# A change to a kernel

A Trainium2 kernel in Tile. Each change is traced through the code before it is run; then its result is given, and at the end why.

## The reference

~~~python
import numpy as np
def setup_inputs():
    batch, m, k, h, n = 16, 512, 768, 3072, 768
    return {
        "x": np.random.randn(batch, m, k).astype(np.float32),
        "w1": np.random.randn(k, h).astype(np.float32),
        "b1": np.random.randn(h).astype(np.float32),
        "w2": np.random.randn(h, n).astype(np.float32),
    }
def reference(x: np.ndarray, w1: np.ndarray, b1: np.ndarray,
              w2: np.ndarray) -> np.ndarray:
    y = np.matmul(x, w1) + b1
    y = np.maximum(y, 0)
    return np.matmul(y, w2).astype(np.float32)
import numpy as _np_drawn
_drawn = setup_inputs
def setup_inputs():
    _np_drawn.random.seed(7499854)
    return _drawn()
~~~

## The kernel

This version passes the check below.

~~~python
from contextlib import ExitStack
import concourse.bass as bass
import concourse.tile as tile
from concourse import bass_utils, mybir
from concourse._compat import with_exitstack
from concourse.masks import make_identity
FP32 = mybir.dt.float32
BF16 = mybir.dt.bfloat16
@with_exitstack
def kernel_body(
    ctx: ExitStack,
    tc: tile.TileContext,
    x: bass.AP,
    w1: bass.AP,
    b1: bass.AP,
    w2: bass.AP,
    out: bass.AP,
):
    nc = tc.nc
    P = 128
    xf = x.flatten_outer_dims()
    of = out.flatten_outer_dims()
    M, K = xf.shape
    K2, H = w1.shape
    H2, N = w2.shape
    assert K2 == K and H2 == H
    KS = K // P
    HS = H // P
    M_BLK = 512
    MSUB = M_BLK // P
    NBLK = M // M_BLK
    NF = 384
    NH = N // NF
    const_pool = ctx.enter_context(tc.tile_pool(name="const", bufs=1))
    w1_sb = const_pool.tile([P, KS, H], BF16)
    w2_sb = const_pool.tile([P, HS, N], BF16)
    b1_sb = const_pool.tile([P, HS], FP32)
    ident = const_pool.tile([P, P], BF16)
    make_identity(nc, ident)
    xload_pool = ctx.enter_context(tc.tile_pool(name="xload", bufs=8))
    xt_pool = ctx.enter_context(tc.tile_pool(name="xt", bufs=3))
    yt_pool = ctx.enter_context(tc.tile_pool(name="yt", bufs=2))
    osb_pool = ctx.enter_context(tc.tile_pool(name="osb", bufs=6))
    tr_psum = ctx.enter_context(tc.tile_pool(name="trps", bufs=2, space=bass.MemoryType.PSUM))
    mm1_psum = ctx.enter_context(tc.tile_pool(name="mm1ps", bufs=2, space=bass.MemoryType.PSUM))
    mm2_psum = ctx.enter_context(tc.tile_pool(name="mm2ps", bufs=4, space=bass.MemoryType.PSUM))
    w1r = w1.rearrange("(ko ki) h -> ki ko h", ki=P)
    def load_xblock(blk):
        m0 = blk * M_BLK
        xls = []
        for ms in range(MSUB):
            xl = xload_pool.tile([P, K], BF16, name="xl")
            nc.gpsimd.dma_start(
                out=xl, in_=xf[m0 + ms * P: m0 + (ms + 1) * P, :])
            xls.append(xl)
        return xls
    def transpose_xblock(xls):
        xt = xt_pool.tile([P, KS, M_BLK], BF16, name="xt")
        for ms in range(MSUB):
            trp = tr_psum.tile([P, KS, P], BF16, name="trp")
            for k in range(KS):
                nc.tensor.transpose(trp[:, k, :],
                                    xls[ms][:, k * P:(k + 1) * P], ident)
            nc.vector.tensor_copy(out=xt[:, :, ms * P:(ms + 1) * P], in_=trp)
        return xt
    def load_w1(ht0, ht1):
        for ht in range(ht0, ht1):
            nc.gpsimd.dma_start(out=w1_sb[:, :, ht * P:(ht + 1) * P],
                                in_=w1r[:, :, ht * P:(ht + 1) * P])
    def load_w2(h0, h1):
        for h in range(h0, h1):
            nc.gpsimd.dma_start(out=w2_sb[:, h, :],
                                in_=w2[h * P:(h + 1) * P, :])
    def mm1(xt):
        yt = yt_pool.tile([P, HS, M_BLK], BF16, name="yt")
        for ht in range(HS):
            ps = mm1_psum.tile([P, M_BLK], FP32, name="mm1p")
            for k in range(KS):
                nc.tensor.matmul(ps,
                                 lhsT=w1_sb[:, k, ht * P:(ht + 1) * P],
                                 rhs=xt[:, k, :],
                                 start=(k == 0), stop=(k == KS - 1))
            nc.scalar.activation(out=yt[:, ht, :], in_=ps,
                                 func=mybir.ActivationFunctionType.Relu,
                                 bias=b1_sb[:, ht:ht + 1])
        return yt
    def mm2(blk, yt):
        m0 = blk * M_BLK
        for ms in range(MSUB):
            osb = osb_pool.tile([P, N], FP32, name="osb")
            pss = [mm2_psum.tile([P, NF], FP32, tag="mm2", name="mm2p")
                   for _ in range(NH)]
            for h in range(HS):
                for j in range(NH):
                    nc.tensor.matmul(pss[j],
                                     lhsT=yt[:, h, ms * P:(ms + 1) * P],
                                     rhs=w2_sb[:, h, j * NF:(j + 1) * NF],
                                     start=(h == 0), stop=(h == HS - 1))
            for j in range(NH):
                nc.vector.tensor_copy(out=osb[:, j * NF:(j + 1) * NF],
                                      in_=pss[j])
            nc.sync.dma_start(out=of[m0 + ms * P: m0 + (ms + 1) * P, :],
                              in_=osb)
    xls0 = load_xblock(0)
    nc.sync.dma_start(out=b1_sb, in_=b1.rearrange("(t p) -> p t", p=P))
    load_w1(0, 6)
    xls1 = load_xblock(1)
    load_w1(6, HS)
    load_w2(0, HS)
    xls_next = [xls0, xls1]
    for blk in range(NBLK):
        xls = xls_next.pop(0)
        xt = transpose_xblock(xls)
        if blk + 2 < NBLK:
            xls_next.append(load_xblock(blk + 2))
        yt = mm1(xt)
        mm2(blk, yt)
_INS = ['x', 'w1', 'b1', 'w2']
_OUTS = [((16, 512, 768), 'float32')]
def kernel(**inputs):
    import numpy as _np
    import concourse.bacc as _bacc
    import concourse.tile as _tile
    from concourse import mybir as _mybir
    from concourse.bass_utils import run_bass_kernel_spmd as _run
    nc = _bacc.Bacc("TRN2", target_bir_lowering=False, num_devices=1)
    arrays, args = {}, []
    for name in _INS:
        a = _np.ascontiguousarray(inputs[name])
        if a.dtype.kind in "iu":
            a = a.astype(_np.int64)
        arrays[f"in_{name}_dram"] = a
        args.append(nc.dram_tensor(f"in_{name}_dram", a.shape, _mybir.dt.from_np(a.dtype), kind="ExternalInput").ap())
    for i, (shape, dtype) in enumerate(_OUTS):
        dt = _mybir.dt.from_np(_np.dtype(dtype))
        args.append(nc.dram_tensor(f"out_{i}_dram", shape, dt, kind="ExternalOutput").ap())
    with _tile.TileContext(nc) as tc:
        kernel_body(tc, *args)
    r = _run(nc, [arrays], core_ids=[0])
    got = tuple(r.results[0][f"out_{i}_dram"] for i in range(len(_OUTS)))
    return got[0]
~~~

## The check

Each version is built for the chip and then run in the instruction-level simulator with its race detector on. The run must end, and the outputs must be finite and agree with the reference within bounds. A version can fail by a data race, a semaphore race, a deadlock, NaN or inf, wrong values, a read of memory that it has not written, or a refusal by the build. The simulator fills memory that was never written with NaN and refuses most reads of bytes that still belong to an earlier tile. Tile gives a tile its slot at its first write; tiles of one tag take their slots in the order in which the code first writes them, while other ready work may be reordered; a deadlock over slots is found when the kernel is built. The race detector takes semaphore waits and drains, with what follows from them, as order. Queue order serves between TensorE's matmuls and transposes, except in the row-tile case below; on another engine it does not order a compute instruction's write after an earlier compute instruction's read, whatever the distance. It also counts as data races, when nothing orders them, two engines on one PSUM bank and 32-partition quadrant, reads included; two matmuls from different row tiles of one tiling mode into one bank and quadrant; and two Pool instructions in which different Q7 cores both read or both write the same 16 partitions, the cores being counted from each operand's start partition. A wait on an engine's compute instruction covers its earlier compute instructions. Most reads of SBUF or PSUM bytes last written under another tensor's name are refused, padding included.

## Change 1, to the kernel above

~~~diff
--- before.py
+++ after.py
@@ -5,7 +5,434 @@
 from concourse._compat import with_exitstack
 from concourse.masks import make_identity
 FP32 = mybir.dt.float32
+FP16 = mybir.dt.float16
 BF16 = mybir.dt.bfloat16
+I32 = mybir.dt.int32
+ALU = mybir.AluOpType
+ACTF = mybir.ActivationFunctionType
+AX = mybir.AxisListType
+PSUM = bass.MemoryType.PSUM
+P = 128
+YS = 1.0 / 16.0
+X_HI, W1_HI, W2_HI, B_HI = 10.0, 12.0, 4096.0, 60000.0
+X_LO, W1_LO, W2_LO = 0.125, 0.125, 2.0 ** -6
+def general_path(ctx, tc, xf, w1, b1, w2, of):
+    nc = tc.nc
+    M, K = xf.shape
+    H, N = w2.shape
+    KS, HS, MB = K // P, H // P, 512
+    NF = N // 2
+    const = ctx.enter_context(tc.tile_pool(name="gconst", bufs=1))
+    w1_sb = const.tile([P, KS, H], BF16, name="gw1")
+    w2_sb = const.tile([P, HS, N], BF16, name="gw2")
+    b1_sb = const.tile([P, HS], FP32, name="gb1")
+    ident = const.tile([P, P], BF16, name="gident")
+    make_identity(nc, ident)
+    nc.sync.dma_start(out=b1_sb, in_=b1.rearrange("(t p) -> p t", p=P))
+    nc.gpsimd.dma_start(out=w1_sb, in_=w1.rearrange("(t p) h -> p t h", p=P))
+    nc.gpsimd.dma_start(out=w2_sb, in_=w2.rearrange("(t p) n -> p t n", p=P))
+    xl_pool = ctx.enter_context(tc.tile_pool(name="gxl", bufs=2))
+    xt_pool = ctx.enter_context(tc.tile_pool(name="gxt", bufs=2))
+    yt_pool = ctx.enter_context(tc.tile_pool(name="gyt", bufs=2))
+    o_pool = ctx.enter_context(tc.tile_pool(name="go", bufs=4))
+    ps_t = ctx.enter_context(tc.tile_pool(name="gpt", bufs=2, space=PSUM))
+    ps_1 = ctx.enter_context(tc.tile_pool(name="gp1", bufs=2, space=PSUM))
+    ps_2 = ctx.enter_context(tc.tile_pool(name="gp2", bufs=4, space=PSUM))
+    for m0 in range(0, M, MB):
+        xt = xt_pool.tile([P, KS, MB], BF16, name="gxt")
+        for r in range(0, MB, P):
+            xl = xl_pool.tile([P, K], BF16, name="gxl")
+            nc.gpsimd.dma_start(out=xl, in_=xf[m0 + r:m0 + r + P, :])
+            pt = ps_t.tile([P, KS, P], BF16, name="gpt")
+            for k in range(KS):
+                nc.tensor.transpose(pt[:, k, :], xl[:, k * P:(k + 1) * P], ident)
+            nc.vector.tensor_copy(out=xt[:, :, r:r + P], in_=pt)
+        yt = yt_pool.tile([P, HS, MB], BF16, name="gyt")
+        for h in range(HS):
+            ps = ps_1.tile([P, MB], FP32, name="gp1")
+            for k in range(KS):
+                nc.tensor.matmul(ps, lhsT=w1_sb[:, k, h * P:(h + 1) * P],
+                                 rhs=xt[:, k, :], start=(k == 0), stop=(k == KS - 1))
+            nc.scalar.activation(out=yt[:, h, :], in_=ps, func=ACTF.Relu,
+                                 bias=b1_sb[:, h:h + 1])
+        for r in range(0, MB, P):
+            o = o_pool.tile([P, N], FP32, name="go")
+            for j in range(2):
+                ps = ps_2.tile([P, NF], FP32, name="gp2")
+                for h in range(HS):
+                    nc.tensor.matmul(ps, lhsT=yt[:, h, r:r + P],
+                                     rhs=w2_sb[:, h, j * NF:(j + 1) * NF],
+                                     start=(h == 0), stop=(h == HS - 1))
+                nc.vector.tensor_copy(out=o[:, j * NF:(j + 1) * NF], in_=ps)
+            nc.sync.dma_start(out=of[m0 + r:m0 + r + P, :], in_=o)
+class Strassen:
+    B11, B21, B12, B22, T2, T3, T4 = range(7)
+    T1 = B12
+    A11, A12, A22, A21, S1, S2, S4 = range(7)
+    S3 = A21
+    NCH, TP, MH = 2, 6, 512
+    def __init__(self, ctx, tc, xf, w1, b1, w2, of):
+        self.tc, self.nc = tc, tc.nc
+        self.xf, self.w1, self.b1, self.w2, self.of = xf, w1, b1, w2, of
+        self.M, self.K = xf.shape
+        self.H, self.N = w2.shape
+        self.NH = self.N // 2
+        self.NSB = self.M // (2 * self.MH)
+        self.NIT = self.NCH * self.NSB
+        assert self.K == 6 * P and self.H == self.NCH * 2 * self.TP * P
+        def pool(name, bufs, **kw):
+            return ctx.enter_context(tc.tile_pool(name=name, bufs=bufs, **kw))
+        self.const = pool("const", 1)
+        self.wpool = pool("w", 1)
+        self.xnat_pool = pool("xnat", 2)
+        self.xt_pool = pool("xt", 2)
+        self.xs_pool = pool("xs", 2)
+        self.y_pool = pool("y", self.TP + 3)
+        self.s_pool = pool("s", 2)
+        self.o_pool = pool("o", 2)
+        self.pa = pool("pa", 3, space=PSUM)
+        self.pb = pool("pb", 2, space=PSUM)
+        self.pc = pool("pc", 3, space=PSUM)
+        self.w1s = [None] * self.TP
+        self.w2s = [None] * self.TP
+        self.x = {}
+        self.y = {}
+        self.nstat = 0
+    def constants(self):
+        nc = self.nc
+        HS = self.H // P
+        self.ident = self.const.tile([P, P], FP16, name="ident")
+        make_identity(nc, self.ident)
+        self.b1_sb = self.const.tile([P, HS], FP32, name="b1_sb")
+        nc.sync.dma_start(out=self.b1_sb, in_=self.b1.rearrange("(t p) -> p t", p=P))
+        self.b1y = self.const.tile([P, HS], FP32, name="b1y")
+        nc.vector.tensor_scalar(out=self.b1y, in0=self.b1_sb, scalar1=YS, scalar2=None,
+                                op0=ALU.mult)
+        self.xstat = self.const.tile([P, self.M // P], FP32, name="xstat")
+        self.w1stat = self.const.tile([P, self.NCH * self.TP], FP32, name="w1stat")
+        self.w2stat = self.const.tile([P, self.NCH * self.TP], FP32, name="w2stat")
+    def load_w1(self, c, t):
+        nc = self.nc
+        w = self.wpool.tile([P, 7, 3, P], FP16, name=f"w1s{t}")
+        self.w1s[t] = w
+        w1r = self.w1.rearrange("(k p) h -> p k h", p=P)
+        for half in range(2):
+            h0 = ((2 * c + half) * self.TP + t) * P
+            nc.gpsimd.dma_start(
+                out=w[:, 2 * half:2 * half + 2].rearrange("p a k h -> p (a k) h"),
+                in_=w1r[:, :, h0:h0 + P])
+    def load_w2(self, c, t):
+        nc = self.nc
+        w = self.wpool.tile([P, 7, self.NH], FP16, name=f"w2s{t}")
+        self.w2s[t] = w
+        for half in range(2):
+            h0 = ((2 * c + half) * self.TP + t) * P
+            nc.gpsimd.dma_start(
+                out=w[:, half:half + 3:2, :],
+                in_=self.w2[h0:h0 + P, :].rearrange("p (a n) -> p a n", a=2))
+    def sums_w(self, w):
+        nc = self.nc
+        for o, i, j in ((self.T3, self.B22, self.B12), (self.T1, self.B12, self.B11),
+                        (self.T2, self.B22, self.T1), (self.T4, self.B21, self.T2)):
+            nc.vector.tensor_tensor(out=w[:, o], in0=w[:, i], in1=w[:, j],
+                                    op=ALU.subtract)
+    def stat_w(self, stat, c, t, w):
+        free = "p a k h -> p (a k h)" if len(w.shape) == 4 else "p a n -> p (a n)"
+        i = c * self.TP + t
+        self.nc.vector.tensor_reduce(out=stat[:, i:i + 1], in_=w[:, 0:4].rearrange(free),
+                                     axis=AX.X, op=ALU.max, apply_absolute_value=True)
+    def load_x(self, it):
+        nc = self.nc
+        m0 = (it % self.NSB) * 2 * self.MH
+        self.xnat = []
+        for half in range(2):
+            xn = self.xnat_pool.tile([P, 4, self.K], FP16, name="xn")
+            r = self.xf[m0 + half * self.MH:m0 + (half + 1) * self.MH, :]
+            nc.gpsimd.dma_start(out=xn, in_=r.rearrange("(s p) k -> p s k", p=P))
+            self.xnat.append(xn)
+    def alloc_x(self, it):
+        xt = self.xt_pool.tile([P, 6, 2 * self.MH], FP16, name="xt")
+        xs = self.xs_pool.tile([P, 4, 3, self.MH], FP16, name="xs")
+        self.x[it] = (xt, xs)
+    def transpose_x_dma(self, it, half):
+        xt, _ = self.x[it]
+        for s in range(4):
+            c0 = half * self.MH + s * P
+            self.nc.sync.dma_start_transpose(out=xt[:, :, c0:c0 + P],
+                                             in_=self.xnat[half][:, s, :])
+    def transpose_x_pe(self, it):
+        nc = self.nc
+        xt, _ = self.x[it]
+        for half in range(2):
+            for s in range(4):
+                pt = self.pa.tile([P, 6, P], FP16, name="a")
+                for k in range(6):
+                    nc.tensor.transpose(pt[:, k, :],
+                                        self.xnat[half][:, s, k * P:(k + 1) * P], self.ident)
+                c0 = half * self.MH + s * P
+                if s % 2:
+                    nc.scalar.copy(out=xt[:, :, c0:c0 + P], in_=pt)
+                else:
+                    nc.vector.tensor_copy(out=xt[:, :, c0:c0 + P], in_=pt)
+    def stat_x(self, it, half, s):
+        i = (it * 2 + half) * 4 + s
+        self.nc.vector.tensor_reduce(out=self.xstat[:, i:i + 1],
+                                     in_=self.xnat[half][:, s, :], axis=AX.X, op=ALU.max,
+                                     apply_absolute_value=True)
+    def sums_x(self, it, which):
+        nc = self.nc
+        xt, xs = self.x[it]
+        a11, a12 = xt[:, 0:3, 0:self.MH], xt[:, 3:6, 0:self.MH]
+        a21, a22 = xt[:, 0:3, self.MH:], xt[:, 3:6, self.MH:]
+        o, i, j, op = (
+            (xs[:, 0], a21, a22, ALU.add),
+            (xs[:, 1], xs[:, 0], a11, ALU.subtract),
+            (xs[:, 2], a11, a21, ALU.subtract),
+            (xs[:, 3], a12, xs[:, 1], ALU.subtract))[which]
+        nc.vector.tensor_tensor(out=o, in0=i, in1=j, op=op)
+    def first(self, it, t):
+        nc = self.nc
+        c = it // self.NSB
+        xt, xs = self.x[it]
+        w = self.w1s[t]
+        MH = self.MH
+        g = {}
+        h1, h2 = (2 * c * self.TP + t), ((2 * c + 1) * self.TP + t)
+        bias1, bias2 = self.b1y[:, h1:h1 + 1], self.b1y[:, h2:h2 + 1]
+        y = self.y_pool.tile([P, 7, MH], FP16, name=f"y_{it}_{t}", tag="y")
+        self.y[it, t] = y
+        def mm(ps, rhs, slot, start):
+            for k in range(3):
+                nc.tensor.matmul(ps, lhsT=w[:, slot, k, :], rhs=rhs[:, k, :],
+                                 start=(start and k == 0), stop=(k == 2),
+                                 skip_group_check=True)
+        def p1():
+            g["a"] = self.pa.tile([P, MH], FP32, name="a")
+            mm(g["a"], xt[:, 0:3, 0:MH], self.B11, True)
+            g["s1"] = self.s_pool.tile([P, MH], FP32, name="s1", bufs=1)
+            nc.scalar.activation(out=g["s1"], in_=g["a"], func=ACTF.Identity,
+                                 bias=bias1, scale=YS)
+        def p2():
+            g["b"] = self.pb.tile([P, MH], FP32, name="b")
+            mm(g["b"], xt[:, 3:6, 0:MH], self.B21, True)
+            nc.vector.scalar_tensor_tensor(out=y[:, self.A11], in0=g["b"], scalar=YS,
+                                           in1=g["s1"], op0=ALU.mult, op1=ALU.add)
+        def p6():
+            mm(g["a"], xs[:, 1], self.T2, False)
+            g["s2"] = self.s_pool.tile([P, MH], FP32, name="s2")
+            nc.scalar.activation(out=g["s2"], in_=g["a"], func=ACTF.Identity,
+                                 bias=bias2, scale=YS)
+        def p5():
+            g["c"] = self.pc.tile([P, MH], FP32, name="c")
+            mm(g["c"], xs[:, 0], self.T1, True)
+            g["s5"] = self.s_pool.tile([P, MH], FP32, name="s5", bufs=1)
+            nc.scalar.activation(out=g["s5"], in_=g["c"], func=ACTF.Identity,
+                                 bias=bias2, scale=YS)
+        def p7():
+            mm(g["a"], xs[:, 2], self.T3, False)
+            nc.vector.scalar_tensor_tensor(out=y[:, self.A22], in0=g["a"], scalar=YS,
+                                           in1=g["s5"], op0=ALU.mult, op1=ALU.add)
+        def p3():
+            mm(g["c"], xs[:, 3], self.B22, False)
+            nc.vector.scalar_tensor_tensor(out=y[:, self.A12], in0=g["c"], scalar=YS,
+                                           in1=g["s2"], op0=ALU.mult, op1=ALU.add)
+            nc.vector.tensor_scalar(out=y[:, 0:3], in0=y[:, 0:3], scalar1=0.0,
+                                    scalar2=None, op0=ALU.max)
+        def p4():
+            mm(g["a"], xt[:, 3:6, MH:], self.T4, False)
+            nc.scalar.activation(out=y[:, self.A21], in_=g["a"], func=ACTF.Relu,
+                                 bias=bias1, scale=YS)
+            tt = nc.vector.tensor_tensor
+            tt(out=y[:, self.S1], in0=y[:, self.A21], in1=y[:, self.A22], op=ALU.add)
+            tt(out=y[:, self.S3], in0=y[:, self.A11], in1=y[:, self.A21], op=ALU.subtract)
+            tt(out=y[:, self.S2], in0=y[:, self.S1], in1=y[:, self.A11], op=ALU.subtract)
+            tt(out=y[:, self.S4], in0=y[:, self.A12], in1=y[:, self.S2], op=ALU.subtract)
+        return [p1, p2, p6, p5, p7, p3, p4]
+    def second(self, it, j):
+        nc = self.nc
+        c, sb = divmod(it, self.NSB)
+        NH = self.NH
+        ys = [self.y[it, t] for t in range(self.TP)]
+        ws = list(self.w2s)
+        g = {}
+        inv = 1.0 / YS
+        def mm(ps, op, slot, start):
+            for t in range(self.TP):
+                nc.tensor.matmul(ps, lhsT=ys[t][:, op, j * P:(j + 1) * P],
+                                 rhs=ws[t][:, slot, :], start=(start and t == 0),
+                                 stop=(t == self.TP - 1), skip_group_check=True)
+        def copy(name, ps):
+            g[name] = self.s_pool.tile([P, self.MH], FP32, name=name,
+                                       bufs=2 if name == "s2" else 1)
+            nc.scalar.activation(out=g[name][:, 0:NH], in_=ps, func=ACTF.Copy, scale=inv)
+        def add(o, ps, s):
+            nc.vector.scalar_tensor_tensor(out=o, in0=ps, scalar=inv, in1=g[s][:, 0:NH],
+                                           op0=ALU.mult, op1=ALU.add)
+        def store(o, half):
+            r = sb * 2 * self.MH + half * self.MH + j * P
+            if c == 0:
+                nc.sync.dma_start(out=self.of[r:r + P, :], in_=o)
+            else:
+                nc.gpsimd.dma_start(out=self.of[r:r + P, :], in_=o, accum_op=ALU.add)
+        def p1():
+            g["a"] = self.pa.tile([P, self.MH], FP32, name="a")[:, 0:NH]
+            mm(g["a"], self.A11, self.B11, True)
+            copy("s1", g["a"])
+        def p2():
+            g["b"] = self.pb.tile([P, self.MH], FP32, name="b")[:, 0:NH]
+            mm(g["b"], self.A12, self.B21, True)
+            g["o1"] = self.o_pool.tile([P, self.N], FP32, name="o1")
+            add(g["o1"][:, 0:NH], g["b"], "s1")
+        def p6():
+            mm(g["a"], self.S2, self.T2, False)
+            copy("s2", g["a"])
+        def p5():
+            g["c"] = self.pc.tile([P, self.MH], FP32, name="c")[:, 0:NH]
+            mm(g["c"], self.S1, self.T1, True)
+            copy("s5", g["c"])
+        def p7():
+            mm(g["a"], self.S3, self.T3, False)
+            g["o2"] = self.o_pool.tile([P, self.N], FP32, name="o2")
+            add(g["o2"][:, NH:], g["a"], "s5")
+        def p3():
+            mm(g["c"], self.S4, self.B22, False)
+            add(g["o1"][:, NH:], g["c"], "s2")
+            store(g["o1"], 0)
+        def p4():
+            mm(g["a"], self.A22, self.T4, False)
+            nc.scalar.activation(out=g["o2"][:, 0:NH], in_=g["a"], func=ACTF.Copy,
+                                 scale=inv)
+            store(g["o2"], 1)
+        return [p1, p2, p6, p5, p7, p3, p4]
+    def out_of_range(self):
+        nc = self.nc
+        viol = self.const.tile([P, 7], FP32, name="viol")
+        ext = self.const.tile([P, 7], FP32, name="ext")
+        col = 0
+        for stat, hi, lo in ((self.xstat, X_HI, X_LO), (self.w1stat, W1_HI, W1_LO),
+                             (self.w2stat, W2_HI, W2_LO)):
+            for op, lim, cmp in ((ALU.max, hi, ALU.is_gt), (ALU.min, lo, ALU.is_lt)):
+                e = ext[:, col:col + 1]
+                nc.vector.tensor_reduce(out=e, in_=stat, axis=AX.X, op=op)
+                nc.vector.tensor_scalar(out=viol[:, col:col + 1], in0=e, scalar1=lim,
+                                        scalar2=None, op0=cmp)
+                col += 1
+        e = ext[:, col:col + 1]
+        nc.vector.tensor_reduce(out=e, in_=self.b1_sb, axis=AX.X, op=ALU.max,
+                                apply_absolute_value=True)
+        nc.vector.tensor_scalar(out=viol[:, col:col + 1], in0=e, scalar1=B_HI,
+                                scalar2=None, op0=ALU.is_gt)
+        ones = self.const.tile([P, 1], FP16, name="ones")
+        nc.vector.memset(ones, 1.0)
+        v16 = self.const.tile([P, 7], FP16, name="v16")
+        nc.vector.tensor_copy(out=v16, in_=viol)
+        ps = self.pb.tile([P, self.MH], FP32, name="b")
+        nc.tensor.matmul(ps[0:1, 0:7], lhsT=ones, rhs=v16, start=True, stop=True)
+        tot = self.const.tile([1, 1], FP32, name="tot")
+        nc.vector.tensor_reduce(out=tot, in_=ps[0:1, 0:7], axis=AX.X, op=ALU.add)
+        flag = self.const.tile([1, 1], I32, name="flag")
+        nc.vector.tensor_copy(out=flag, in_=tot)
+        return nc.values_load(flag[0:1, 0:1], min_val=0, max_val=7 * P,
+                              skip_runtime_bounds_check_because="a count of at most 7 * 128")
+    def run(self):
+        TP, NSB, NIT = self.TP, self.NSB, self.NIT
+        self.constants()
+        self.load_w1(0, 0)
+        self.load_x(0)
+        for t in range(1, TP):
+            self.load_w1(0, t)
+        self.alloc_x(0)
+        self.transpose_x_pe(0)
+        self.sums_w(self.w1s[0])
+        for i in range(4):
+            self.sums_x(0, i)
+        for half in range(2):
+            for s in range(4):
+                self.stat_x(0, half, s)
+        self.load_x(1)
+        for t in range(TP):
+            self.load_w2(0, t)
+        groups = []
+        def m1(it, t):
+            groups.append(("m1", it, t))
+        for t in range(TP):
+            m1(0, t)
+        for it in range(NIT):
+            if it + 1 < NIT:
+                m1(it + 1, 0)
+                m1(it + 1, 1)
+            for j in range(4):
+                groups.append(("m2", it, j))
+            if it + 1 < NIT:
+                for t in range(2, TP):
+                    m1(it + 1, t)
+        order = sorted((7 * n + 2 * i, n, i) for n in range(len(groups)) for i in range(7))
+        steps = {}
+        self.bad = None
+        for _, n, i in order:
+            kind, it, q = groups[n]
+            if i == 0:
+                self.before(kind, it, q)
+                steps[n] = (self.first if kind == "m1" else self.second)(it, q)
+            steps[n][i]()
+            self.after(kind, it, q, i)
+            if i == 6:
+                del steps[n]
+    def before(self, kind, it, q):
+        if kind == "m1" and it == 0 and q >= 1:
+            self.sums_w(self.w1s[q])
+        if kind == "m1" and it == self.NSB and q in (0, 1):
+            pass
+    def after(self, kind, it, q, i):
+        TP, NSB, NIT = self.TP, self.NSB, self.NIT
+        if kind == "m1" and it >= 1 and q == 0 and i == 0 and it + 1 < NIT:
+            self.load_x(it + 1)
+        if kind == "m2" and it + 2 < NIT:
+            if q == 0 and i == 1:
+                self.alloc_x(it + 2)
+                self.transpose_x_dma(it + 2, 0)
+            if q == 0 and i == 4:
+                self.transpose_x_dma(it + 2, 1)
+            if q in (1, 2) and it + 2 < NSB and i in (0, 2, 3, 5):
+                self.stat_x(it + 2, q - 1, (0, 2, 3, 5).index(i))
+            if q == 2 and i in (1, 4):
+                self.sums_x(it + 2, i // 4)
+            if q == 3 and i in (1, 4):
+                self.sums_x(it + 2, 2 + i // 4)
+        if kind == "m1" and it == 0:
+            if q == 1 and i == 0:
+                self.alloc_x(1)
+                self.transpose_x_dma(1, 0)
+                self.transpose_x_dma(1, 1)
+            if q == 3 and i in (1, 2, 4, 6):
+                self.stat_x(1, 0, (1, 2, 4, 6).index(i))
+            if q == 4 and i in (1, 2, 4, 6):
+                self.stat_x(1, 1, (1, 2, 4, 6).index(i))
+            if q == 5 and i in (0, 2, 4, 6):
+                self.sums_x(1, i // 2)
+        if kind == "m1" and it == 1 and q in (0, 1) and i in (1, 3, 5):
+            self.sums_w(self.w2s[3 * q + i // 2])
+        if kind == "m2" and it in (1, NSB + 1) and i in (1, 4):
+            k = q * 2 + i // 4
+            if k < TP:
+                self.stat_w(self.w1stat, it // NSB, k, self.w1s[k])
+        if kind == "m2" and it in (2, NSB + 2) and i in (1, 4):
+            k = q * 2 + i // 4
+            if k < TP:
+                self.stat_w(self.w2stat, it // NSB, k, self.w2s[k])
+        if kind == "m1" and it == NSB - 1 and i == 6:
+            self.load_w1(1, q)
+        if kind == "m2" and it == NSB - 2 and q == 3 and i in (2, 5):
+            self.sums_w(self.w1s[i // 3])
+        if kind == "m2" and it == NSB - 1 and i == 3:
+            self.sums_w(self.w1s[2 + q])
+        if kind == "m2" and it == NSB - 1 and q == 3 and i == 6:
+            for t in range(TP):
+                self.load_w2(1, t)
+        if kind == "m1" and it == NSB + 1 and q in (0, 1) and i in (1, 3, 5):
+            self.sums_w(self.w2s[3 * q + i // 2])
+        if kind == "m2" and it == NSB + 3 and q == 3 and i == 6:
+            self.bad = self.out_of_range()
 @with_exitstack
 def kernel_body(
     ctx: ExitStack,
@@ -16,105 +443,15 @@
     w2: bass.AP,
     out: bass.AP,
 ):
-    nc = tc.nc
-    P = 128
     xf = x.flatten_outer_dims()
     of = out.flatten_outer_dims()
-    M, K = xf.shape
-    K2, H = w1.shape
-    H2, N = w2.shape
-    assert K2 == K and H2 == H
-    KS = K // P
-    HS = H // P
-    M_BLK = 512
-    MSUB = M_BLK // P
-    NBLK = M // M_BLK
-    NF = 384
-    NH = N // NF
-    const_pool = ctx.enter_context(tc.tile_pool(name="const", bufs=1))
-    w1_sb = const_pool.tile([P, KS, H], BF16)
-    w2_sb = const_pool.tile([P, HS, N], BF16)
-    b1_sb = const_pool.tile([P, HS], FP32)
-    ident = const_pool.tile([P, P], BF16)
-    make_identity(nc, ident)
-    xload_pool = ctx.enter_context(tc.tile_pool(name="xload", bufs=8))
-    xt_pool = ctx.enter_context(tc.tile_pool(name="xt", bufs=3))
-    yt_pool = ctx.enter_context(tc.tile_pool(name="yt", bufs=2))
-    osb_pool = ctx.enter_context(tc.tile_pool(name="osb", bufs=6))
-    tr_psum = ctx.enter_context(tc.tile_pool(name="trps", bufs=2, space=bass.MemoryType.PSUM))
-    mm1_psum = ctx.enter_context(tc.tile_pool(name="mm1ps", bufs=2, space=bass.MemoryType.PSUM))
-    mm2_psum = ctx.enter_context(tc.tile_pool(name="mm2ps", bufs=4, space=bass.MemoryType.PSUM))
-    w1r = w1.rearrange("(ko ki) h -> ki ko h", ki=P)
-    def load_xblock(blk):
-        m0 = blk * M_BLK
-        xls = []
-        for ms in range(MSUB):
-            xl = xload_pool.tile([P, K], BF16, name="xl")
-            nc.gpsimd.dma_start(
-                out=xl, in_=xf[m0 + ms * P: m0 + (ms + 1) * P, :])
-            xls.append(xl)
-        return xls
-    def transpose_xblock(xls):
-        xt = xt_pool.tile([P, KS, M_BLK], BF16, name="xt")
-        for ms in range(MSUB):
-            trp = tr_psum.tile([P, KS, P], BF16, name="trp")
-            for k in range(KS):
-                nc.tensor.transpose(trp[:, k, :],
-                                    xls[ms][:, k * P:(k + 1) * P], ident)
-            nc.vector.tensor_copy(out=xt[:, :, ms * P:(ms + 1) * P], in_=trp)
-        return xt
-    def load_w1(ht0, ht1):
-        for ht in range(ht0, ht1):
-            nc.gpsimd.dma_start(out=w1_sb[:, :, ht * P:(ht + 1) * P],
-                                in_=w1r[:, :, ht * P:(ht + 1) * P])
-    def load_w2(h0, h1):
-        for h in range(h0, h1):
-            nc.gpsimd.dma_start(out=w2_sb[:, h, :],
-                                in_=w2[h * P:(h + 1) * P, :])
-    def mm1(xt):
-        yt = yt_pool.tile([P, HS, M_BLK], BF16, name="yt")
-        for ht in range(HS):
-            ps = mm1_psum.tile([P, M_BLK], FP32, name="mm1p")
-            for k in range(KS):
-                nc.tensor.matmul(ps,
-                                 lhsT=w1_sb[:, k, ht * P:(ht + 1) * P],
-                                 rhs=xt[:, k, :],
-                                 start=(k == 0), stop=(k == KS - 1))
-            nc.scalar.activation(out=yt[:, ht, :], in_=ps,
-                                 func=mybir.ActivationFunctionType.Relu,
-                                 bias=b1_sb[:, ht:ht + 1])
-        return yt
-    def mm2(blk, yt):
-        m0 = blk * M_BLK
-        for ms in range(MSUB):
-            osb = osb_pool.tile([P, N], FP32, name="osb")
-            pss = [mm2_psum.tile([P, NF], FP32, tag="mm2", name="mm2p")
-                   for _ in range(NH)]
-            for h in range(HS):
-                for j in range(NH):
-                    nc.tensor.matmul(pss[j],
-                                     lhsT=yt[:, h, ms * P:(ms + 1) * P],
-                                     rhs=w2_sb[:, h, j * NF:(j + 1) * NF],
-                                     start=(h == 0), stop=(h == HS - 1))
-            for j in range(NH):
-                nc.vector.tensor_copy(out=osb[:, j * NF:(j + 1) * NF],
-                                      in_=pss[j])
-            nc.sync.dma_start(out=of[m0 + ms * P: m0 + (ms + 1) * P, :],
-                              in_=osb)
-    xls0 = load_xblock(0)
-    nc.sync.dma_start(out=b1_sb, in_=b1.rearrange("(t p) -> p t", p=P))
-    load_w1(0, 6)
-    xls1 = load_xblock(1)
-    load_w1(6, HS)
-    load_w2(0, HS)
-    xls_next = [xls0, xls1]
-    for blk in range(NBLK):
-        xls = xls_next.pop(0)
-        xt = transpose_xblock(xls)
-        if blk + 2 < NBLK:
-            xls_next.append(load_xblock(blk + 2))
-        yt = mm1(xt)
-        mm2(blk, yt)
+    with ExitStack() as main:
+        s = Strassen(main, tc, xf, w1, b1, w2, of)
+        with tc.manual_schedule():
+            s.run()
+    with tc.If(s.bad > 0, preferred_fallthrough_block=False):
+        with ExitStack() as general:
+            general_path(general, tc, xf, w1, b1, w2, of)
 _INS = ['x', 'w1', 'b1', 'w2']
 _OUTS = [((16, 512, 768), 'float32')]
 def kernel(**inputs):
~~~

### Trace

1. Hunks.
- Hunk 1 adds constants, `general_path` (the old kernel with pools gconst, gxl, gxt, gyt, go, gpt, gp1, gp2) and class `Strassen`. SBUF pools: const, w (tags w1s0-5, w2s0-5), xnat, xt, xs, y (9 slots), s, o. PSUM pools: pa 3, pb 2, pc 3. It adds DMA transposes, accumulating stores and a range flag.
- Hunk 2 runs `s.run()` under `tc.manual_schedule()`, then `general_path` under `tc.If(s.bad > 0)`. NSB = 8192/1024 = 8, NIT = 16, NH = 384.

2. SBUF bytes per partition. w1s 6×7×3×128×2 = 32256; w2s 6×7×384×2 = 32256; xn 2×6144 = 12288; xt 2×12288 = 24576; xs 2×12288 = 24576; y 9×7168 = 64512; s1 2048, s2 4096, s5 2048; o1 and o2 4×3072 = 12288. Subtotal 210944. Const: ident 256, b1_sb 96, b1y 96, xstat 256, w1stat 48, w2stat 48, viol 28, ext 28, ones 2, v16 14, tot 4, flag 4 = 880; padded to 32 bytes, 992. Total 211936. The Trainium skill, SBUF — State Buffer, leaves about 208 KiB = 212992 bytes after the descriptor scratch. It fits by about 1 KiB; any further reservation is not in the printed lines. The general pools open after `main` closes. PSUM is 3+2+3 = 8 banks; `pt` takes 1536 bytes under tag "a".

3. Algebra, first stage. Slots 0,1 get k-chunks 0-2 and 3-5 of half 0 (B11, B21); slots 2,3 get B12, B22. `sums_w`: T3 = B22−B12, then T1 = B12−B11 in place, T2 = B22−T1, T4 = B21−T2, the negated Winograd term. Bank a holds P1, then +P6, +P7, +A22·T4 = C21. `s1`+P2 = C11 with bias1. `s5` (P5+bias2) + (P1+P6+P7) = C22. `s2` carries bias2 and c = P5+P3 holds no bias, giving C12 with one bias2. The ReLU covers `y[:, 0:3]` = A11, A12, A22; A21 gets Relu in p4. S1 reads A21 before S3 overwrites it. `load_w2` maps half 0 to slots 0,2 and half 1 to slots 1,3, which matches B11,B12 and B21,B22. The second stage repeats the scheme with scale 16.

4. PSUM accumulation across `stop`. Each of a, b, c fills a bank of its own, and only p1, p2, p5 set `start`. The Trainium skill, PSUM — Partial Sum Buffer, says `last_mm` leaves the bits set and a synchronised mid-group read is allowed. Step i of group n sits at time 7n+2i. Tile a lives 7n to 7n+12, c 7n+6 to 7n+10: at most two a's are live in 3 slots.

5. s tiles. s1 is written at 7n and read at 7n+2; s5 at 7n+6 and 7n+8; the next writes come 7 later, so bufs=1 suffices. s2 is written at 7n+4 and read at 7n+10; two slots.

6. y slots. Group order: m1(0,0..5), then per it: m1(it+1,0), m1(it+1,1), m2(it,0..3), m1(it+1,2..5). Eight y tiles are live through m2(it). With m2(it,3) = n, m1(it+1,2) first writes y at 7n+9, taking the ninth slot. m1(it+1,3) writes at 7n+16, after the last read of y(it,·) at 7n+12. No slot cycle.

7. xt and xs slots. xt(1) takes the second slot. `alloc_x(it+2)` and `transpose_x_dma(it + 2, 0)` come at m2(it,0), i=1, and need the slot of xt(it). Its last reader is m1(it,5) p4, three groups earlier. xs(it+2) is written in m2(it,2..3); with m2(it,2) = n, which=0,1 at 7n+2 and 7n+8, which=2,3 at 7n+9 and 7n+15. S1 precedes S2, which precedes S4. First use is m1(it+2,0), five groups later.

8. `self.xnat` timing. `load_x(1)` follows `stat_x(0)`. `load_x(it+1)` runs at m1(it,0), i=0: load_x(2) at m1(1,0) = group 6, time 42. Does it displace block 1 early? `stat_x(1,1,·)` ends in group 4 at 28+12 = 40, before 42. Later, load_x(it+2) at m1(it+1,0) precedes the transposes and stats of m2(it), and load_x(it+3) comes after them. xstat columns run (it·2+half)·4+s up to 63 for it ≤ 7; all 64 are written.

9. DMA transpose. fp16, SBUF destination, all issued from `nc.sync`, so one stream; offsets are multiples of 256 bytes. The output is `[P,6,128]` from `[P,768]`. How `dma_start_transpose` maps this pair is not printed; the blockwise reading matches `transpose_x_pe`.

10. w1 reload. `load_w1(1,q)` fires at m1(7,q), i=6. That is after p4, the last step of m1(7,q), so the old tile's readers are all traced before the reload. With m2(7,0) = n, m1(7,5) is n−3 and loads at 7n−9, before any of these sums. c=0 sums come from `before`, once per tile.

11. w2. `load_w2(1,t)` follows m2(7,3) p4. Sums sit at m1(9,0) and m1(9,1), i = 1,3,5, indices 3q+0,1,2. With m2(8,0) = n, the last sum is at 7(n−1)+10 = 7n+3. p1 (7n, B11) and p2 (7n+2, B21) read raw slots; p6 reads T2 at 7n+4, after it. The same holds for c=0 with m1(1,·). Closed by one time unit.

12. Weight statistics. In m2(1), k = 2q + i//4 covers 0..5; w1 is still c=0. it=9 writes columns 6..11, and w2 likewise at it=2 and it=10. Slot 2 holds T1, up to about 7, under 12. `out_of_range` at m2(11,3) follows all of them. Row maxima of normal data lie well inside the limits, so the flag is 0 and the general path is skipped. `ps[0:1, 0:7]` is written before it is read.

13. Ranges. |y|/16 is about 10 at most, S4 a few times that; x sums stay under about 20.

14. Stores. For c=0 every row is written by a plain `nc.sync` DMA; c=1 accumulates through `nc.gpsimd`, the engine that the Trainium skill, DMA: Bandwidth & Descriptors, requires for accumulate, along with a wait on the earlier DMA. Tile draws dependencies from access history. In addition o1/o2 have two slots, so a tile two groups later cannot be written until the earlier store completes, which orders row r's first store long before its accumulate at it+8. o2 is filled by p7 and p4, o1 by p2 and p3, before each store. Each `scalar_tensor_tensor` has one PSUM input.

15. Weighing. No fault is certain. The remaining risks are the 1 KiB SBUF margin, the unprinted handling of the 3-D DMA transpose and `manual_schedule`, and tolerance. The riskiest new access is p6 of m2(8,0) reading T2 of `w2s[5]`, closed by `self.sums_w(self.w2s[3 * q + i // 2])` one step earlier. The version is expected to pass.

Verdict before the run: it passes the check (chance of passing: 66 in 100).

### Result

The version read memory that it had not written, or went out of bounds.

~~~text
RuntimeError: Attempt to read data for sbuf tensor y_15_5_8058 (id: 786) accessed memory that's potentially conflicting with
  - y_14_2_7454 (line 202, id: 729)
~~~

## Trying a fix

The message says that a read of `y_15_5_8058` (id 786) meets bytes of `y_14_2_7454` (line 202, id 729). The y tiles are numbered 6·it+t, so these are 95 and 86: nine apart, one slot of nine. The slot is legitimate; the read comes too early. For it = 15 no `m1(it + 1, ...)` precedes the `m2` groups, so m1(15,5) is group 155 and m2(15,0) is 156. `second`'s p2 reads A12 at 1094, but `first`'s p3 writes it at 1095. Likewise p1 reads A11 at 1092, before the ReLU at 1095, and p6 reads S2 at 1096, before p4 at 1097. The `order = sorted(...)` line sets this off. A repair must start the last `m2` groups after 1097; shifting them there cures all three reads.

~~~diff
--- before.py
+++ after.py
@@ -367,5 +367,7 @@
                 for t in range(2, TP):
                     m1(it + 1, t)
-        order = sorted((7 * n + 2 * i, n, i) for n in range(len(groups)) for i in range(7))
+        last = groups.index(("m2", NIT - 1, 0))
+        order = sorted((7 * n + 7 * (n >= last) + 2 * i, n, i)
+                       for n in range(len(groups)) for i in range(7))
         steps = {}
         self.bad = None
~~~

The four last groups start 7 units later: p1 at 1099, p2 at 1101 and p6 at 1103, all after p4 of m1(15,5) at 1097. Earlier iterations have two `m1` groups in between and keep their order. No tile is added, and fewer PSUM and s tiles are live at the seam; `after` does nothing in `m2` of it = 15. What remains is whatever the early stop hid: the last accumulating stores, the skipped `tc.If` body and the tolerance. Chance of passing: 85 in 100.

The patched version passed the check.

The run confirms that the shift removes the refused read and that nothing hidden behind it fails; the patched version was not run on a chip. The patch cures the fault. "A repair must start the last `m2` groups after 1097" is false: a start at 1096 suffices, with p1 after 1095 and p6 at 1100. The shift of 7 thus gives up the trace overlap of m1(15,5) with m2(15,0).

## Why change 1 failed

The rule comes from the code and the check: a read traced before its write takes the slot's old bytes, and most reads of bytes of an earlier tile are refused. Before the change, `mm1(xt)` was traced whole before `mm2(blk, yt)`, so every write of `yt` preceded its reads. A chip would be harmed too: the matmuls would consume stale and unrectified y (not run).

The trace in hindsight. Step 6 gave the group order without the printed guards `if it + 1 < NIT`, took the steady pattern to hold for it = 15, counted slots only, and closed with "No slot cycle". It compared a later tile's write with the last read of y(it,·). No step set the writes of a y tile in `first` against the first reads of that same tile in `second`. Step 11 made that comparison for w2 with adjacent groups (7n+3 against 7n+4); applied to y on the last trip, with m2(15,0) = n, it gives A12 written at 7n+3 and read at 7n+2.

Step 15's "No fault is certain" is therefore false: the trace order alone fixes the fault. Two slips change nothing. In step 2 the const tiles padded to 32 bytes sum to 1024, not 992, for a total of 211968. In step 10, `before` sums the c=0 weights only for `q >= 1`; `run` sums `w1s[0]` by `self.sums_w(self.w1s[0])`.

To carry over. In a hand-staggered schedule where groups overlap by a time formula, write out the group list for the last trip, where guards such as `if it + 1 < NIT` drop the spacing groups. Then compare the time of the last write that the consumer needs in each slice of a producer's tile (for A11 the ReLU in p3, not the write in p2) with its first read time in the consumer.
